# A change to a kernel

A Trainium2 kernel in raw Bass. Each change is traced through the code before it is run; then its result is given, and at the end why.

## The inputs

From the reference program:

~~~python
D_MODEL = 1024
BATCH = 1
SEQ = 256
DEPTH = 2
CHUNK = 64
N_A_LAYERS = DEPTH // 2
N_B_LAYERS = DEPTH - N_A_LAYERS
MIX_WIDTH = D_MODEL
MEM_TOKENS = 256
MEM_HEADS = 4
MEM_WIDTH = D_MODEL // 4
MEM_HEAD_DIM = MEM_WIDTH // MEM_HEADS
A_WIDTH = MIX_WIDTH - MEM_WIDTH
A_HEADS = 4
A_HEAD_DIM = A_WIDTH // A_HEADS
A_CONV = 4
B_HEAD_DIM = 64
B_HEADS = A_WIDTH // B_HEAD_DIM
B_WIDTH = B_HEADS * B_HEAD_DIM
BAND_CHUNKS = 9
BAND = BAND_CHUNKS * CHUNK
KV_PAD = BAND - CHUNK
MAX_REL = 128
REL_SIZE = MAX_REL + CHUNK
D_FF = ((8 * D_MODEL // 3 + 127) // 128) * 128
FFN_CONV = 3
A_IN = 4 * A_WIDTH + 2 * A_HEADS + MEM_WIDTH
B_IN = B_WIDTH + MEM_WIDTH
EPS = 1e-6
GRID_W = 64
CTX_LEN = 256
NA_HEADS = 8
NA_HEAD_DIM = 64
NA_WIDTH = NA_HEADS * NA_HEAD_DIM
NA_KH = 8
NA_KW = 16
HG_HEADS = 4
HG_KEY_DIM = 128
HG_VAL_DIM = 128
HG_KEY = HG_HEADS * HG_KEY_DIM
HG_VAL = HG_HEADS * HG_VAL_DIM
HG_CHUNK = 32
D_FF_2 = 2816
CONV_W = 3
N_EVEN = (DEPTH + 1) // 2
N_ODD = DEPTH // 2
def setup_inputs(seed=0):
    out = dict(first_inputs(seed))
    for name, value in second_inputs(seed + 1).items():
        if name != "x":
            out[name + "_2"] = value
    return out
def setup_inputs(seed=0):
    import zlib
    import numpy as np
    out = dict(_drawn_inputs(seed))
    spreads = {}
    factors = {'a_conv_b': 6.293,
     'ffn_conv_b': 3.687,
     'norm_mix_w_2': 4.556,
     'norm_ffn_w_2': 5.873,
     'na_rpb_2': 8.0,
     'hg_lb_logits_2': 8.0,
     'hg_norm_w_2': 8.0,
     'od_conv_b_2': 64.0,
     'ffn_conv_b_2': 8.0,
     'final_norm_w_2': 8.228}
    for name, (base, spread) in spreads.items():
        noise = np.random.default_rng([zlib.crc32(name.encode()), seed]).standard_normal(out[name].shape)
        drawn = base * np.exp(spread * noise) if base else spread * noise
        out[name] = __import__('jax').numpy.asarray(drawn.astype(out[name].dtype))
    for name, factor in factors.items():
        out[name] = (out[name] * factor).astype(out[name].dtype)
    return out
~~~

## The kernel

This version passes the check below. Parts that the changes do not touch are left out, as marked.

~~~python
import concourse.bass as bass
from concourse import mybir
from contextlib import ExitStack
FP = mybir.dt.float32
FR = mybir.dt.float32r
U32 = mybir.dt.uint32
ACT = mybir.ActivationFunctionType
ALU = mybir.AluOpType
AXX = mybir.AxisListType.X
P = 128
D = 1024
KB = D // P
T = 256
EPS = 1e-6
FF = 2816
NI = FF // 256
RING = 3
# ... lines 18 to 20 left out
HGH = 4
CH = 32
NCH = T // CH
STREAM = [
    ("mk0", 1, "fm", "ctx"), ("mv0", 1, "tm", "ctx"), ("mk1", 1, "fm", "ctx"), ("mv1", 1, "tm", "ctx"),
    ("a_qk", 6, "fm", "lat"), ("a_v", 3, "tm", "lat"), ("a_o", 3, "fm", "lat"), ("a_qm", 1, "fm", "lat"),
    ("ada_a", 8, "ada", None), ("a_out", 4, "fm", "mix"), ("ffn0", 3 * NI, "ffn", "lat"),
    ("kv_k", 3, "fm", "lat"), ("kv_v", 3, "tm", "lat"), ("b_q", 3, "fm", "lat"), ("b_qm", 1, "fm", "lat"),
    ("ada_b", 16, "ada", None), ("b_out", 4, "fm", "mix"), ("ffn1", 3 * NI, "ffn", "lat"),
    ("e_ff", 2, "fm2", "both"), ("e_fb", 2, "fm2", "both"), ("e_hi", 2, "tm2", "both"),
    ("e_hq", 2, "fm", "lat"), ("e_hg", 2, "fm", "lat"), ("ada_h", 24, "ada", None),
    ("e_nq", 2, "fm", "lat"), ("e_nk", 2, "fm2", "both"), ("e_nv", 2, "tm2", "both"),
# ... lines 33 to 35 left out
class Job:
    def __init__(self, unit, kind, half, src, number, banked):
        self.unit, self.kind, self.half, self.src = unit, kind, half, src
        self.number, self.banked = number, banked
def plan():
    jobs, unit, number, banked, last, ada, seen = {}, 0, 0, 0, [], {}, 0
    for name, units, kind, src in STREAM:
        out = []
        if kind == "ada":
            ada[name] = seen
            seen += units
        for u in range(units):
            for half in range(2 if kind.endswith("2") else 1):
                fills = kind != "ada" and not (kind == "ffn" and ffn_kind(u) == "down")
                out.append(Job(unit + u, kind, half, src, number, banked if fills else None))
                number += 1
                banked += fills
            last.append(number)
        jobs[name] = out
        unit += units
    return jobs, unit, last, ada
def ffn_kind(u):
    if u < 2:
# ... lines 59 to 65 stand in the diff
               ("fin_w2", 8), ("a_conv", 60), ("a_head", 6), ("ffn_conv", 4 * NI * 8), ("od_conv", 32),
               ("ada_b", 96), ("hg_lb", 16), ("hg_w", 4), ("cc", 16), ("gate_b", 8)]:
    VECS[_n] = (_at, _w)
    _at += _w
# ... lines 70 to 76 stand in the diff
HCONS = {"m_f": (0, T), "m_b": (T, T), "scan_f": (512, 512), "scan_b": (1024, 512)}
def build(nc, io, out):
    JN = JOBS
    with ExitStack() as ctx:
# ... lines 81 to 84 left out
        raw = [sb(f"raw{i}", [P, 2048]) for i in range(RING)]
        whi = [sb(f"whi{i}", [P, 2048], FR) for i in range(RING)]
        wlo = [sb(f"wlo{i}", [P, 2048], FR) for i in range(RING)]
# ... lines 88 to 99 left out
        lb = sb("lb", [P, 4, 2, HGH])
# ... lines 101 to 103 left out
        sc_hl = sb("sc_hl", [P, KB, 4], FR)
        mod = sb("mod", [P, 2, 48, 2])
# ... lines 106 to 108 left out
        def area(at, *shape):
            n = 1
            for s in shape:
                n *= s
            assert at + n <= arena_floats, (at, n)
            a = arena[:, at:at + n]
            if len(shape) == 1:
                return a
            if len(shape) == 2:
                return a.rearrange("p (a b) -> p a b", b=shape[1])
            return a.rearrange("p (a b c) -> p a b c", b=shape[1], c=shape[2])
# ... lines 120 to 157 left out
        hf = [area(0, HGH, 512), area(2048, HGH, 512)]
        hv = area(4096, 4, 512)
        hq = area(6144, HGH, T)
        hg = area(7168, HGH, T)
# ... lines 162 to 179 left out
        def vc(name, c=0, n=1):
            at = VECS[name][0] + c
            return vec[:, at:at + n]
        def cn(name):
            if name in HCONS:
                return idle(*HCONS[name])
            at, w = CONS[name]
            return con[:, at:at + w]
        def psum(name):
            return ctx.enter_context(nc.psum_tensor(name, [P, 512], FP))
        L = [psum("L0"), psum("L1")]
        Dn = [psum(f"D{i}") for i in range(4)]
# ... lines 192 to 197 stand in the diff
                        t=bufs[1], q=q[pr:pr + 64, h // 2, qb * P:qb * P + P], k=k(slice(pr, pr + 64), h // 2, w))
        def memory_tiles(layer, q):
            return [tile(h, qb, q, lambda p, c, w: mkv[p, layer, 0, c * T:c * T + w], T,
                         [mkv[:, layer, 1, kb * 256 + h * 64:kb * 256 + h * 64 + 64] for kb in range(2)],
# ... lines 202 to 213 left out
        raw_full = [sem(f"raw_full{i}") for i in range(RING)]
        unit_hi, unit_lo = sem("unit_hi"), sem("unit_lo")
        job_done, job_evac = sem("job_done"), sem("job_evac")
# ... lines 217 to 223 stand in the diff
            "ml_post", "ml_rv", "ml_rs", "ml_h", "mix_hi_done", "mix_lo_done", "ffn_act", "hdh_done", "hdl_done", "down_done",
            "at_sc", "at_max", "at_exp", "at_nrm", "at_tp", "at_pt", "at_o", "bias_ready", "hgf_sig", "hgq_silu",
            "lb_in", "lb_exp", "hg_fg", "hg_g", "hg_b", "hg_bd", "hg_e", "hg_kd", "hg_att", "hg_kdt",
            "hg_am", "hg_u", "hg_st", "hg_o", "hg_sq", "hg_ss", "hg_rv", "hg_rs", "hg_h", "od_h")}
        MIX = {"ml": 2, "memA": 4, "B": 12, "hg": 16, "na": 20, "od": 24}
# ... lines 229 to 232 left out
        def evacuated(name):
            j = JOBS[name][0]
            return j.banked
        def finished(name):
            return JOBS[name][-1].number + 1
        block = ctx.enter_context(nc.Block())
        @block.sync
        def _(sp):
            for v in range(RING):
                sp.dma_start(raw[v][:], io["units"][v]).then_inc(raw_full[v], 16)
            whole = NU // RING
            with sp.Fori(1, whole) as g:
                for r in range(RING):
                    sp.wait_ge(unit_lo, RING * g + (r + 1 - RING))
                    sp.dma_start(raw[r][:], io["units"][bass.ds(RING * g + r, 1)].rearrange("a p n -> (a p) n")) \
                        .then_inc(raw_full[r], 16)
            for v in range(whole * RING, NU):
                sp.wait_ge(unit_lo, v - RING + 1)
                sp.dma_start(raw[v % RING][:], io["units"][v]).then_inc(raw_full[v % RING], 16)
            for k in range(KB):
                sp.wait_ge(R["t_done"], KB * N_FINAL + k + 1)
# ... lines 254 to 256 left out
        def _(gp):
            def windows(ap, pattern):
                return bass.AP(tensor=ap.tensor, offset=ap.offset, ap=pattern)
            def lo(j):
# ... lines 261 to 263 left out
                nc.gpsimd.tensor_tensor(wlo[v % RING][:], raw[v % RING][:], whi[v % RING][:].bitcast(FP),
                                        ALU.subtract).then_inc(unit_lo, 1)
            nc.gpsimd.memset(ones[:], 1.0).then_inc(R["ones_set"], 1)
            gp.wait_ge(ld["con"], 16)
            for h in range(MH):
                gp.wait_ge(R["ml_e"], h + 1)
                for c in (0, T):
                    nc.gpsimd.tensor_tensor(m_e[:, c:c + P], m_e[:, c:c + P], cn("causal"), ALU.mult) \
                        .then_inc(R["ml_mask"], 1)
                for j in JOBS["ada_a"][2 * h:2 * h + 2]:
                    lo(j)
            gp.wait_ge(R["rs_done"], 3)
# ... lines 276 to 281 left out
            for j in JOBS["ada_b"]:
# ... lines 283 to 287 left out
            for j in JOBS["ada_h"]:
# ... lines 289 to 291 left out
                for h in range(8):
                    gp.dma_start(nbias[64 - 64 * half:128 - 64 * half, 6 * h:6 * h + 6, :],
                                 windows(io["nax"][h, 1 - half, 0:64], [[1, 64], [127, 6], [1, 64]])) \
                        .then_inc(ld["nbias"], 16)
# ... lines 296 to 309 stand in the diff
                for n, j in enumerate(JOBS[name]):
                    upto(j.unit + 2)
                    if after:
                        act.wait_ge(job_evac, j.banked + 1)
                        after(n, j)
            def square(src, i):
                A.activation(sq[:, 2 * i:2 * i + 2, :], src[:, 2 * i:2 * i + 2, :], ACT.Square) \
                    .then_inc(R["sq_done"], 1)
            def root():
                stats[0] += 1
                act.wait_ge(R["rv_done"], stats[0])
                A.activation(rs[:], var[:], ACT.Sqrt).then_inc(R["rs_done"], 1)
# ... lines 322 to 326 left out
            def apply(shift=None, col=0, before=None):
                base = KB * applied[0]
                applied[0] += 1
                if before:
                    act.wait_ge(job_done, before)
                for k in range(KB):
                    act.wait_ge(R["t_done"], base + k + 1)
                    dst = h_hi[:, k, col:col + T]
                    if shift is None:
                        A.activation(dst, t[:, k, :], ACT.Copy).then_inc(R["h_hi_done"], 1)
                    else:
                        A.activation(dst, t[:, k, :], ACT.Identity, bias=shift(k)).then_inc(R["h_hi_done"], 1)
            def ffn_parts(n):
                return lambda i: (R["x_ready"], 4 * n + i + 1)
            def attention(tl, t0, g0, ahead=False):
                n = len(tl)
                for i in range(n + 5):
                    if i < n:
# ... lines 345 to 348 left out
                        A.activation(a["p"][g % 3][:, 0:a["w"]], SB_[g % 3][:, 0:a["w"]], ACT.Exp,
                                     bias=small[g % 3][:, 0:1], accum_out=small[g % 3][:, 1:2]) \
                            .then_inc(R["at_exp"], 1)
                    if 0 <= i - 2 < n:
# ... lines 353 to 356 left out
                        A.activation(a["t"][g % 2][:, 0:a["w"]], PT_[g % 2][:, 0:a["w"]], ACT.Copy) \
                            .then_inc(R["at_pt"], 1)
                    if i >= 4 and (i - 4) % 4 == 3:
                        gg = (i - 4) // 4
                        act.wait_ge(R["at_o"], t0 + i - 3)
# ... lines 362 to 367 stand in the diff
                def wh(r, i):
                    s = (u0 + r) % RING
                    act.wait_ge(raw_full[s], i * 16 + 16 * ((u0 + r) // RING + 1))
                    act.wait_ge(job_done, i * 3 + (j0 + r - RING + 1))
                    A.activation(whi[s][:], raw[s][:], ACT.Copy).then_inc(unit_hi, 1)
                def gate(i):
                    act.wait_ge(job_evac, i * 2 + (b0 + 1))
                    A.activation(f_s, f_y, func).then_inc(R["ffn_act"], 1)
                def hidden(i, down):
                    act.wait_ge(job_evac, i * 2 + (b0 + 2))
                    if down is not None:
                        act.wait_ge(job_done, down)
                    A.activation(hd_hi[:], f_h, ACT.Copy).then_inc(R["hdh_done"], 1)
                upto(u0 + 2)
                gate(0)
                upto(u0 + 3)
                hidden(0, None)
                upto(u0 + 4)
                gate(1)
                upto(u0 + 5)
                upto(u0 + 6)
# ... lines 389 to 395 left out
                made[0] = u0 + 3 * (NI - 1) + 1
                i = NI - 1
                upto(u0 + 3 * i + 1)
                gate(i)
                upto(u0 + 3 * i + 2)
                upto(u0 + 3 * i + 3)
# ... lines 402 to 408 left out
            A.activation(h_hi[:, :, T:512], t[:], ACT.Copy).then_inc(R["ctx_hi"], 1)
# ... lines 410 to 414 left out
            A.activation(sc[:].rearrange("p k n -> p (k n)"), vc("cc", 0, 16), ACT.Silu).then_inc(R["cc_ready"], 1)
            act.wait_ge(R["cc_ready"], 1)
            A.activation(sc_hl[:, :, 0:2], sc[:], ACT.Copy).then_inc(R["sc_hi"], 1)
# ... lines 418 to 423 left out
            def q_silu(n, j):
                dst = (aq if n < 3 else ak)[:, 2 * (n % 3):2 * (n % 3) + 2, :]
                A.activation(dst, m_y[n % 2], ACT.Silu).then_inc(R["q_silu"], 1)
            def o_sig(n, j):
                dst = ao[:, 2 * n:2 * n + 2, :]
                A.activation(dst, dst, ACT.Sigmoid).then_inc(R["o_sig"], 1)
            jobs("a_qk", q_silu)
            act.wait_ge(R["gate_in"], 1)
            A.activation(g_row[0:4, 2, :], g_row[0:4, 2, :], ACT.Exp).then_inc(R["gate_e"], 1)
            act.wait_ge(R["gate_e"], 1)
            A.activation(g_row[0:4, 2, :], g_row[0:4, 2, :], ACT.Ln, bias=1.0).then_inc(R["gate_l"], 1)
            jobs("a_v")
            act.wait_ge(R["row_ready"], 1)
            A.activation(g_row[0:4, 5, :], g_row[0:4, 5, :], ACT.Exp, scale=-1.0).then_inc(R["em_exp"], 1)
            jobs("a_o", o_sig)
            jobs("a_qm")
            for h in range(MH + 1):
                if h < MH:
# ... lines 442 to 444 left out
                    A.activation(m_e, m_arg, ACT.Exp).then_inc(R["ml_e"], 1)
                if h:
                    _, _, pr = pieces(h - 1)
                    act.wait_ge(R["ml_num"], h)
                    if h > 1:
                        act.wait_ge(R["ml_ss"], h - 1)
                    A.activation(m_sq[:, 0, :], Dn[2][:, 0:T], ACT.Square).then_inc(R["ml_sq"], 1)
# ... lines 452 to 457 stand in the diff
                act.wait_ge(R["ml_h"], 4 * i + 4)
                A.activation(mix_hi[:, 3 * i:3 * i + 3, :], m_hm[:, 3 * i:3 * i + 3, :], ACT.Copy) \
                    .then_inc(R["mix_hi_done"], 1)
# ... lines 461 to 466 left out
            apply(before=finished("ffn0"))
            jobs("kv_k")
            jobs("kv_v")
            apply(before=finished("kv_v"))
# ... lines 471 to 478 left out
            applied[0] += 1
            stat(ctxx, lambda i: (ld["ctx"], 16))
            act.wait_ge(R["mod_ready"], 1)
            apply(lambda k: mod[:, 0, k, 1:2], T)
            stat(x, lambda i: (R["t_done"], KB * 5 + 2 * i + 2))
            apply(lambda k: mod[:, 0, k, 0:1])
            def f_sig(d):
                def run(n, j):
                    A.activation(hf[d][:, n, :], hf[d][:, n, :], ACT.Sigmoid).then_inc(R["hgf_sig"], 1)
                return run
            def hq_silu(dst):
                def run(n, j):
                    A.activation(dst[:, 2 * n:2 * n + 2, :], dst[:, 2 * n:2 * n + 2, :], ACT.Silu) \
# ... lines 492 to 499 left out
            A.activation(lb[:, 0:2], lb[:, 0:2], ACT.Exp).then_inc(R["lb_exp"], 1)
            ada0 = JOBS["ada_h"][0].unit
            for e in range(2 * HGH + 2):
                s = e % 2
                if e < 2 * HGH:
                    act.wait_ge(R["hg_fg"], e + 1)
                    A.activation(s_b[s], s_fg[s], ACT.Ln).then_inc(R["hg_g"], 1)
                if 0 < e <= 2 * HGH:
                    act.wait_ge(R["hg_att"], e)
                    A.activation(s_kt.rearrange("p a b -> p (a b)"), Dn[1][:], ACT.Copy).then_inc(R["hg_kdt"], 1)
                if 0 < e < 2 * HGH:
                    upto(ada0 + 3 * e)
                if e < 2 * HGH:
                    act.wait_ge(R["hg_b"], e + 1)
                    if e > 1:
                        act.wait_ge(R["hg_o"], e - 1)
                    A.activation(s_q[s], s_b[s][:, 0:T], ACT.Exp).then_inc(R["hg_e"], 1)
                    A.activation(s_k[s], s_b[s][:, 0:T], ACT.Exp, scale=-1.0).then_inc(R["hg_e"], 1)
                    ends = s_b[s][:, CH - 1:T:CH] if s == 0 else s_b[s][:, 0:T:CH]
                    A.activation(s_dec[s][:], ends, ACT.Exp).then_inc(R["hg_e"], 1)
                    act.wait_ge(R["hg_bd"], e + 1)
                    A.activation(s_bd[s], s_bd[s], ACT.Exp).then_inc(R["hg_e"], 1)
                    if e:
                        upto(ada0 + 3 * e + 1)
                if e >= 2 and e % 2 == 0:
                    h = e // 2 - 1
                    act.wait_ge(R["hg_o"], e)
                    A.activation(hf[0][:, h, 0:T], L[h % 2][:, 0:T], ACT.Square).then_inc(R["hg_sq"], 1)
                if e >= 3 and e % 2 == 1:
                    h = (e - 3) // 2
                    act.wait_ge(R["hg_rv"], h + 1)
                    A.activation(rs[:], var[:], ACT.Sqrt).then_inc(R["hg_rs"], 1)
                    act.wait_ge(R["hg_h"], h + 1)
                    A.activation(mix_hi[:, 4 + h, :], hf[0][:, h, T:512], ACT.Copy).then_inc(R["mix_hi_done"], 1)
# ... lines 534 to 539 stand in the diff
            attention(T_N, len(T_A) + len(T_B), 10)
            jobs("e_out", lambda n, j: square(x, n))
            root()
            apply(lambda k: mod[:, 0, 24 + k, 0:1])
# ... lines 544 to 546 left out
            apply(lambda k: mod[:, 1, k, 0:1])
            jobs("o_b")
            def o_round(n, j):
                if n % 2:
                    act.wait_ge(R["od_h"], n // 2 + 1)
                    A.activation(mix_hi[:, n - 1:n + 1, :], ocv, ACT.Copy).then_inc(R["mix_hi_done"], 1)
# ... lines 553 to 555 left out
            apply(lambda k: mod[:, 1, 24 + k, 0:1])
# ... lines 557 to 559 left out
        def _(dve):
            V = nc.vector
            steps, made, stats, applied, rounded = [0], [0], [0], [0], [0]
            def step(ins):
                ins.then_inc(dve_step, 1)
                steps[0] = steps[0] + 1
            def sync():
                dve.wait_ge(dve_step, steps[0])
            def lo(v):
                dve.wait_ge(unit_hi, v + 1)
                V.tensor_tensor(wlo[v % RING][:], raw[v % RING][:], whi[v % RING][:].bitcast(FP), ALU.subtract) \
                    .then_inc(unit_lo, 1)
            def upto(v):
                while made[0] <= min(v, NU - 1) and made[0] not in ADA_UNITS:
                    lo(made[0])
                    made[0] += 1
            def past_ada(name):
                assert made[0] == JOBS[name][0].unit
                made[0] = JOBS[name][-1].unit + 1
                dve.wait_ge(unit_lo, made[0])
# ... lines 580 to 582 left out
            def jobs(name, evac, after={}):
                for n, j in enumerate(JOBS[name]):
                    upto(j.unit + 2)
                    dve.wait_ge(job_done, j.number + 1)
# ... lines 587 to 591 left out
            def stat(dim=D):
                dve.wait_ge(R["ss_done"], stats[0] + 1)
# ... lines 594 to 596 left out
                V.reciprocal(var[:], var[:]).then_inc(R["rv_done"], 1)
            def apply(g, src=None, dst=None, shift=None, col=0, before=None, to_h=True):
                src = x if src is None else src
                dst = t if dst is None else dst
                dve.wait_ge(R["rs_done"], stats[0])
                if before:
                    dve.wait_ge(job_done, before)
                for k in range(KB + 1):
                    if k < KB:
                        V.scalar_tensor_tensor(dst[:, k, :], src[:, k, :], g(k), rs[:], ALU.mult, ALU.mult) \
                            .then_inc(R["t_done"], 1)
                    if to_h and k:
                        q = k - 1
                        dve.wait_ge(R["h_hi_done"], rounded[0] + q + 1)
# ... lines 611 to 664 left out
            def ffn(name, f, offsets, gate=None):
                j0, u0, b0 = JOBS[name][0].number, JOBS[name][0].unit, JOBS[name][0].banked
                at = VECS["ffn_conv"][0] + 8 * NI * f
                g_bank, u_bank = L[b0 % 2], L[(b0 + 1) % 2]
                def wl(r, i):
                    s = (u0 + r) % RING
                    dve.wait_ge(unit_hi, i * 3 + (u0 + r + 1))
                    V.tensor_tensor(wlo[s][:], raw[s][:], whi[s][:].bitcast(FP), ALU.subtract).then_inc(unit_lo, 1)
# ... lines 673 to 677 left out
                def convolve(i, g_job):
                    dve.wait_ge(job_done, g_job + 1)
                    conv(f_y, pair(g_bank[:]), [tap(i, n) for n in range(3)], tap(i, 3), offsets) \
                        .then_inc(job_evac, 1)
                def multiply(i, u_job):
                    dve.wait_ge(job_done, u_job + 1)
# ... lines 684 to 718 left out
                for n in range(4):
                    if n < 3:
                        dve.wait_ge(R["down_done"], 3 * f + n + 1)
                    else:
                        dve.wait_ge(job_done, finished(name))
                    if gate is None:
                        dst = x[:, 2 * n:2 * n + 2, :]
                        V.tensor_tensor(dst, dst, pair(Dn[n][:]), ALU.add).then_inc(R["x_ready"], 1)
# ... lines 727 to 736 left out
            dve.wait_ge(R["ctx_hi"], 1)
            V.tensor_tensor(h_lo[:, :, T:512], t[:], h_hi[:, :, T:512].bitcast(FP), ALU.subtract) \
                .then_inc(R["ctx_lo"], 1)
            upto(1)
            dve.wait_ge(R["sc_hi"], 1)
            V.tensor_tensor(sc_hl[:, :, 2:4], sc[:], sc_hl[:, :, 0:2].bitcast(FP), ALU.subtract) \
                .then_inc(R["sc_lo"], 1)
# ... lines 744 to 751 left out
            def qk_conv(n, j, b):
                if n >= 2:
                    dve.wait_ge(R["q_silu"], n - 1)
                at = VECS["a_conv"][0] + 10 * n
# ... lines 756 to 852 left out
            attention(T_A, 0, 0, MIX["ml"], "ada_a")
# ... lines 854 to 858 left out
            apply(lambda k: vc("kv_g", k), before=finished("ffn0"))
            jobs("kv_k", lambda n, j, b: V.tensor_copy(bk[:, 2 * n:2 * n + 2, :], pair(b[:])))
            jobs("kv_v", lambda n, j, b: V.tensor_copy(bv[:, :, 256 * n:256 * n + 256], pair(b[:])))
            apply(lambda k: vc("mix_g", KB + k), before=finished("kv_v"))
# ... lines 863 to 867 left out
            attention(T_B, len(T_A), 2, MIX["memA"], "ada_b")
            residual("b_out")
            stat()
# ... lines 871 to 882 stand in the diff
                                                 vc(name, at, KB), ALU.add, ALU.mult)
                    if n == len(gains) - 1:
                        ins.then_inc(R["mod_ready"], 1)
                    else:
                        step(ins)
                dve.wait_ge(R["mod_ready"], layer + 1)
# ... lines 889 to 892 left out
            apply(lambda k: gain[:, 0, k:k + 1], src=ctxx, shift=lambda k: mod[:, 0, k, 1:2], col=T)
            stat()
            dve.wait_ge(R["h_lo_done"], rounded[0])
            apply(lambda k: gain[:, 1, k:k + 1], shift=lambda k: mod[:, 0, k, 0:1])
# ... lines 897 to 908 left out
            step(V.tensor_tensor(lb[:, 3], lb[:, 0], lb[:, 1], ALU.add))
# ... lines 910 to 914 left out
            step(V.tensor_scalar(lb[:, 3], lb[:, 2], -1.0, 1.0, ALU.mult, ALU.add))
# ... lines 916 to 919 left out
            dve.wait_ge(R["hgf_sig"], 2 * HGH)
# ... lines 921 to 928 left out
            def forget(e):
                h, d = e // 2, e % 2
                V.tensor_scalar(s_fg[d], hf[d][:, h, :], lb[:, 3, d, h:h + 1], lb[:, 2, d, h:h + 1],
                                ALU.mult, ALU.add).then_inc(R["hg_fg"], 1)
# ... lines 933 to 1015 left out
            V.tensor_tensor(nbias, nbias, cn("na").unsqueeze(1).to_broadcast([P, 48, 64]), ALU.add) \
# ... lines 1017 to 1029 left out
            def short_conv(n):
                dve.wait_ge(job_evac, JOBS["o_cu"][2 * n + 1].banked + 1)
                at = VECS["od_conv"][0] + 8 * n
                if n:
                    dve.wait_ge(R["mix_lo_done"], MIX["na"] + n)
# ... lines 1035 to 1038 left out
                dve.wait_ge(R["mix_hi_done"], MIX["na"] + n + 1)
                V.tensor_tensor(mix_lo[:, 2 * n:2 * n + 2, :], ocv, mix_hi[:, 2 * n:2 * n + 2, :].bitcast(FP),
                                ALU.subtract).then_inc(R["mix_lo_done"], 1)
            for n, j in enumerate(JOBS["o_cu"]):
                upto(j.unit + 2)
                dve.wait_ge(job_done, j.number + 1)
# ... lines 1045 to 1055 left out
        def _(pe):
            mm = nc.tensor.matmul
            stats, h_in = [0], [0]
            def mm3(dst, w, h, start, stop):
                for n, (a, b) in enumerate(((0, 0), (0, 1), (1, 0))):
                    ins = mm(dst, w[a], h[b], start=start and n == 0, stop=stop and n == 2, skip_group_check=True)
                return ins
            def job(j, first=False, h_base=None):
                s = j.unit % RING
                w = [r[s][:].rearrange("p (k n) -> p k n", n=256) for r in (whi, wlo)]
                rows = (mix_hi, mix_lo) if j.src == "mix" else (h_hi, h_lo)
                c0, cw = {"lat": (0, T), "mix": (0, T), "ctx": (T, T), "both": (0, 512)}[j.src]
                pe.wait_ge(unit_lo, j.unit + 1)
# ... lines 1069 to 1071 left out
                for part in range(1 if j.kind == "fm2" else 2):
                    for k in range(KB):
                        if first and part == 0 and h_base is not None:
# ... lines 1075 to 1083 left out
                        else:
                            dst = b[:, part * 256:part * 256 + 256]
                            at = (c0 if j.kind == "tm" else j.half * T) + part * P
                            W = [q[:, k, at:at + P] for q in rows]
                            H = [q[:, k, :] for q in w]
                        ins = mm3(dst, W, H, k == 0, k == KB - 1)
                ins.then_inc(job_done, 1)
            def jobs(name, fresh=False, after={}):
                for n, j in enumerate(JOBS[name]):
                    job(j, n == 0, h_in[0] if fresh else None)
                    if n == 0 and fresh:
# ... lines 1095 to 1110 stand in the diff
                for k in (2 * i, 2 * i + 1):
                    ins = mm(N0[:, 0:T], ones[:, 0:P], sq[:, k, :], start=k == 0, stop=k == KB - 1)
                if i == 3:
                    ins.then_inc(R["ss_done"], 1)
                    stats[0] += 1
# ... lines 1116 to 1122 left out
            def attention(tl, t0, g0, mixbase, ada=None):
                n = len(tl)
                for i in range(n + 3):
                    if i < n:
# ... lines 1127 to 1130 left out
                        ins = mm(b[:, 0:a["w"]], a["q"], a["k"], start=True, stop=a["bias"] is None)
                        if a["bias"] is not None:
                            ins = mm(b[:, 0:a["nb"]], cn("flip"), a["bias"], start=False, stop=True)
                        ins.then_inc(R["at_sc"], 1)
                    if 0 <= i - 2 < n:
# ... lines 1136 to 1139 left out
                        for kb in range(a["w"] // P):
                            ins = nc.tensor.transpose(PT_[g % 2][:, kb * P:kb * P + P],
                                                      a["p"][g % 3][:, kb * P:kb * P + P], ident)
                        ins.then_inc(R["at_tp"], 1)
                    if i >= 3:
# ... lines 1145 to 1151 left out
                        for kb, v in enumerate(a["v"]):
                            ins = mm(dst, v, a["t"][g % 2][:, kb * P:kb * P + P], start=kb == 0,
                                     stop=kb == len(a["v"]) - 1)
# ... lines 1155 to 1160 stand in the diff
                def chunk(r, i, which):
                    s = (u0 + r) % RING
                    pe.wait_ge(unit_lo, i * 3 + (u0 + r + 1))
                    pe.wait_ge(job_evac, i * 2 + (b0 + which - 1))
                    b = L[(b0 + which) % 2]
                    w = [q[s][:].rearrange("p (k n) -> p k n", n=256) for q in (whi, wlo)]
# ... lines 1167 to 1170 left out
                    ins.then_inc(job_done, 1)
                def down(r, i, first=False):
                    s = (u0 + r) % RING
                    pe.wait_ge(unit_lo, i * 3 + (u0 + r + 1))
                    pe.wait_ge(R["hdl_done"], i + f * NI)
                    w = [q[s][:].rearrange("p (k n) -> p k n", n=D) for q in (whi, wlo)]
# ... lines 1177 to 1182 left out
                    ins.then_inc(job_done, 1)
                def last_down():
                    s = (u0 + 3 * NI - 1) % RING
                    pe.wait_ge(unit_lo, u0 + 3 * NI)
                    pe.wait_ge(R["hdl_done"], NI * (f + 1))
                    w = [q[s][:].rearrange("p (k n) -> p k n", n=D) for q in (whi, wlo)]
# ... lines 1189 to 1195 left out
                    ins.then_inc(job_done, 1)
# ... lines 1197 to 1211 left out
            pe.wait_ge(R["ctx_lo"], 1)
            jobs("mk0")
            pe.wait_ge(R["ones_set"], 1)
# ... lines 1215 to 1235 left out
            for tb in range(2):
                ins = nc.tensor.transpose(N0[:, 4 * tb:4 * tb + 4], g_row[0:4, 0, tb * P:tb * P + P],
                                          ident[0:4, 0:4])
# ... lines 1239 to 1241 left out
            def scores(h):
# ... lines 1243 to 1245 left out
                mm(Dn[1][:, 0:T], sel, g_row[0:4, 4, :], start=True, stop=True)
                mm(Dn[1][:, T:512], sel, g_row[0:4, 5, :], start=True, stop=True)
                for sb_, (c, w) in enumerate(((0, T), (T, P))):
                    q0 = T - w
                    mm(Dn[0][:, c:c + w], ak[:, full, sb_ * P:sb_ * P + P], aq[:, full, q0:T],
                       start=True, stop=False)
                    ins = mm(Dn[0][:, c:c + w], ak[hp, half, sb_ * P:sb_ * P + P], aq[hp, half, q0:T],
                             start=False, stop=True)
                ins.then_inc(R["ml_s"], 1)
            def weighted(dst, lhs):
                mm(dst, lhs(0), m_p[:, 0:T], start=True, stop=False)
                return mm(dst[:, P:T], lhs(1), m_p[:, T:T + P], start=False, stop=True)
            pe.wait_ge(R["em_ready"], 1)
            pe.wait_ge(R["q_silu"], 6)
            pe.wait_ge(R["sc_lo"], 1)
            scores(0)
            for h in range(MH):
# ... lines 1263 to 1266 left out
                    scores(h + 1)
                if h:
                    pe.wait_ge(R["ml_post"], h)
# ... lines 1270 to 1280 stand in the diff
            pe.wait_ge(R["mix_lo_done"], MIX["memA"])
            residual("a_out")
            ffn("ffn0", 0)
# ... lines 1284 to 1289 left out
            attention(T_B, len(T_A), 2, MIX["memA"], "ada_b")
# ... lines 1291 to 1303 left out
            def head_sums(h):
                pe.wait_ge(R["hg_sq"], h + 1)
                mm(N0[:, 0:T], ones[:, 0:P], hf[0][:, h, 0:T], start=True, stop=True).then_inc(R["hg_ss"], 1)
            for e in range(2 * HGH):
                h, d = e // 2, e % 2
                pe.wait_ge(R["hg_kd"], e + 1)
                for tb in range(2):
                    mm(Dn[0][:, tb * P:tb * P + P], s_k[d][:, tb * P:tb * P + P], s_q[d][:, tb * P:tb * P + P],
                       start=True, stop=True)
                for b in range(4):
                    ins = nc.tensor.transpose(Dn[1][:, b * P:b * P + P], s_bd[d][:, b * P:b * P + P], ident)
                ins.then_inc(R["hg_att"], 1)
                modulate("ada_h", 3 * e)
# ... lines 1317 to 1319 left out
                for tb in range(2):
                    mm(Dn[1][:, 0:P], s_kt[:, 2 + tb, :], hv[:, 2 + tb, h * P:h * P + P], start=tb == 0,
                       stop=tb == 1)
                for tb in range(2):
                    ins = mm(Dn[2 + tb][:], s_kt[:, tb, :], s_vb[:, tb, :], start=True, stop=True)
                ins.then_inc(R["hg_u"], 1)
                modulate("ada_h", 3 * e + 1)
# ... lines 1327 to 1330 left out
                for tb in range(2):
                    mm(L[h % 2][:, tb * P:tb * P + P], hv[:, tb, h * P:h * P + P], s_am[d][:, tb * P:tb * P + P],
                       start=d == 0 and tb == 0, stop=False, skip_group_check=True)
                for c in range(NCH):
                    ins = mm(L[h % 2][:, c * CH:c * CH + CH], s_st[:, c, :], s_q[d][:, c * CH:c * CH + CH],
                             start=False, stop=d == 1 and c == NCH - 1, skip_group_check=True)
# ... lines 1337 to 1342 stand in the diff
            jobs("e_nv")
            pe.wait_ge(job_evac, evacuated("e_out"))
            pe.wait_ge(R["bias_ready"], 3)
            attention(T_N, len(T_A) + len(T_B), 10, MIX["hg"])
            pe.wait_ge(R["mix_lo_done"], MIX["na"])
# ... lines 1348 to 1354 left out
def kernel(**inputs):
    import numpy as np
    import concourse.bacc as bacc
    from concourse.bass_utils import run_bass_kernel_spmd as run
    a = {k: np.asarray(v) for k, v in inputs.items()}
    def rows(m):
        return np.ascontiguousarray(m.T.reshape(KB, P, -1).transpose(1, 0, 2))
    def cols(v):
        v = v.reshape(v.shape[:-1] + (-1, P))
        return np.moveaxis(v, -1, 0)
# ... lines 1365 to 1367 left out
    def ffn_units(first, second, down):
# ... lines 1369 to 1373 left out
        return np.stack(out + [d[NI - 1]])
# ... lines 1375 to 1378 left out
    ada = [units(a["ada_w_2"][l]) for l in range(2)]
# ... lines 1380 to 1391 left out
    def taps(w, b, order):
        return np.concatenate([cols(w[list(order)]).transpose(0, 2, 1), cols(b)[:, :, None]], axis=2)
# ... lines 1394 to 1396 left out
    parts = {
# ... lines 1398 to 1402 left out
        "ffn_conv": np.stack(ffn_taps, 1),
        "od_conv": taps(a["od_conv_w_2"][0], a["od_conv_b_2"][0], CENTRED),
        "ada_b": cols(a["ada_b_2"]), "hg_lb": cols(a["hg_lb_logits_2"]), "hg_w": cols(a["hg_norm_w_2"][0]),
        "cc": cols(np.stack([a["c_2"][0], a["c_ctx_2"]])).transpose(0, 2, 1),
        "gate_b": np.broadcast_to(a["a_gate_b"][0], (P, 8)),
    }
    vecs = np.concatenate([parts[n].reshape(P, -1) for n in VECS], axis=1)
    i = np.arange(P)
    q, k = i[:, None], i[None, :]
    same = (q // CH) == (k // CH)
    f32 = np.float32
    scan_f, scan_b = np.ones((P, 512), f32), np.ones((P, 512), f32)
# ... lines 1415 to 1419 left out
    start = np.clip(c - 8, 0, 48)[:, None]
    cc = np.arange(64)[None, :]
    consts = {
# ... lines 1423 to 1428 stand in the diff
    hcons = np.concatenate([consts[n] for n in HCONS], axis=1)
    relx = np.pad(a["b_rel_bias"][0][:, ::-1], ((0, 0), (127, 193)), mode="edge")
    nax = np.pad(a["na_rpb_2"][0][:, 4:11, :], ((0, 0), (0, 0), (48, 48)))
    arrays = {
        "x": rows(a["x"][0]), "mem": rows(a["mem"][0]), "ctx": rows(a["ctx_2"][0]),
        "vecs": vecs, "cons": cons, "gate": wa[:, 3072:3080].reshape(KB, P, 8).transpose(1, 0, 2),
        "units": np.concatenate(stream), "hcons": hcons, "relx": relx, "nax": nax,
# ... lines 1436 to 1438 left out
    for n in arrays:
        arrays[n] = np.ascontiguousarray(arrays[n])
# ... lines 1441 to 1446 left out
~~~

## The check

Each version is built for the chip and then run in the instruction-level simulator with its race detector on. The run must end, and the outputs must be finite and agree with the reference within bounds. A version can fail by a data race, a semaphore race, a deadlock, NaN or inf, wrong values, a read of memory that it has not written, or a refusal by the build. The simulator fills memory that was never written with NaN and refuses most reads of bytes that still belong to an earlier tile.

## Change 1, to the kernel above

~~~diff
--- before.py
+++ after.py
@@ -59,7 +59,8 @@
         return ("g", "u")[u]
     return ("g", "u", "down")[(u - 2) % 3] if u < 3 * NI - 1 else "down"
 JOBS, NU, LAST, ADA = plan()
-ADA_UNITS = {j.unit for n in ADA for j in JOBS[n]}
+MODS = [(n, j) for n in ADA for j in JOBS[n]]
+ADA_UNITS = {j.unit for _, j in MODS}
 VECS = {}
 _at = 0
 for _n, _w in [("mix_g", 16), ("ffn_g", 16), ("kv_g", 8), ("fin_g", 8), ("mix_w2", 16), ("ffn_w2", 16),
@@ -70,7 +71,7 @@
 NVEC = _at
 CONS = {}
 _at = 0
-for _n, _w in [("ident", 128), ("flip", 128), ("causal", 128), ("row4", 4), ("na", 64)]:
+for _n, _w in [("ident", 128), ("flip", 128), ("causal", 128), ("row4", 4), ("fold", 2), ("na", 64)]:
     CONS[_n] = (_at, _w)
     _at += _w
 NCON = _at
@@ -192,6 +193,11 @@
         M0 = psum("M0")
         N0 = psum("N0")
         ident = cn("ident")
+        m_rows = M0[0:4, T:512]
+        spare = area(12960, 2 * P)
+        ada_row = {n: (spare[0:4, 0:P], spare[0:4, P:2 * P]) for n in ("ada_a", "ada_b")}
+        ada_row["ada_h"] = (area(14848, P)[0:4], cn("causal")[0:4])
+        m_cols = M0[:, 0:192].rearrange("p (a b) -> p a b", b=2)
         def tile(h, qb, q, k, w, v, mix, bufs, bias=None, nb=0):
             pr = (h % 2) * 64
             return dict(w=w, pr=pr, qb=qb, mix=mix + h // 2, bias=bias, nb=nb, v=v, p=bufs[0],
@@ -217,7 +223,7 @@
         out_done = sem("out_done")
         dve_step, act_step = sem("dve_step"), sem("act_step")
         R = {n: sem(n) for n in (
-            "ones_set", "cc_ready", "sc_hi", "sc_lo", "ctx_hi", "ctx_lo", "sq_done", "ss_done", "rv_done", "rs_done", "t_done",
+            "ones_set", "cc_ready", "sc_hi", "sc_lo", "ada_out", "ada_turned", "ctx_hi", "ctx_lo", "sq_done", "ss_done", "rv_done", "rs_done", "t_done",
             "h_hi_done", "h_lo_done", "x_ready", "mod_ready", "q_silu", "o_sig",
             "gate_tm", "gate_sum", "gate_T", "gate_in", "gate_e", "gate_l", "row_ready", "em_exp", "em_ready",
             "acol_T", "acol_ready", "ml_s", "ml_arg", "ml_e", "ml_mask", "ml_p", "ml_num", "ml_sq", "ml_ss",
@@ -296,14 +302,25 @@
         @block.scalar
         def _(act):
             A = nc.scalar
-            made, stats, applied, rounded = [0], [0], [0], [0]
+            made, stats, applied, copied = [0], [0], [0], [0]
             def hi(v):
                 act.wait_ge(raw_full[v % RING], 16 * (v // RING + 1))
                 if v >= RING:
                     act.wait_ge(job_done, LAST[v - RING])
                 A.activation(whi[v % RING][:], raw[v % RING][:], ACT.Copy).then_inc(unit_hi, 1)
+            def rows_out():
+                name, j = MODS[copied[0]]
+                act.wait_ge(job_done, j.number + 1)
+                if ADA[name] != copied[0]:
+                    act.wait_ge(R["ada_turned"], copied[0])
+                for c in range(2):
+                    A.activation(ada_row[name][c], m_rows[:, c * P:c * P + P], ACT.Copy) \
+                        .then_inc(R["ada_out"], 1)
+                copied[0] += 1
             def upto(v):
                 while made[0] <= min(v, NU - 1):
+                    if copied[0] < len(MODS) and made[0] - RING == MODS[copied[0]][1].unit:
+                        rows_out()
                     hi(made[0])
                     made[0] += 1
             def jobs(name, after=None):
@@ -362,6 +379,7 @@
                         A.activation(mix_hi[:, tl[i - 4]["mix"], :], OB[(g0 + gg) % 2][:, 0:T], ACT.Copy) \
                             .then_inc(R["mix_hi_done"], 1)
                     if ahead and i < n and i % 2:
+                        rows_out()
                         upto(made[0])
             def ffn(name, f, func):
                 j0, u0, b0 = JOBS[name][0].number, JOBS[name][0].unit, JOBS[name][0].banked
@@ -452,6 +470,7 @@
                     A.activation(m_sq[pr:pr + 64, 1, :], Dn[2][pr:pr + 64, T:512], ACT.Square) \
                         .then_inc(R["ml_sq"], 1)
                 upto(JOBS["ada_a"][0].unit + 2 * h + 1)
+            rows_out()
             act.wait_ge(R["ml_rv"], MH)
             A.activation(m_v, m_v, ACT.Sqrt).then_inc(R["ml_rs"], 1)
             for i in range(2):
@@ -534,6 +553,7 @@
                 if e < 2 * HGH:
                     upto(ada0 + 3 * e + 2)
             upto(made[0] + 1)
+            rows_out()
             jobs("e_nq")
             jobs("e_nk")
             jobs("e_nv")
@@ -871,12 +891,9 @@
             apply(lambda k: vc("ffn_g", KB + k))
             ffn("ffn1", 1, CAUSAL3)
             def modulation(layer, gains):
-                dve.wait_ge(job_done, finished(("ada_b", "ada_h")[layer]))
+                dve.wait_ge(R["ada_turned"], 24 * (layer + 1))
                 bias = vc("ada_b", 48 * layer, 48).unsqueeze(2).to_broadcast([P, 48, 2])
-                both = M0[:, 192 * layer:192 * layer + 192].rearrange("p (a b) -> p a b", b=4)
-                step(V.tensor_tensor(mod[:, layer, :, :], both[:, :, 0:2], bias, ALU.add))
-                sync()
-                step(V.tensor_tensor(mod[:, layer, :, :], both[:, :, 2:4], mod[:, layer, :, :], ALU.add))
+                step(V.tensor_tensor(mod[:, layer, :, :], m_cols[:, 48 * layer:48 * layer + 48, :], bias, ALU.add))
                 sync()
                 for n, (slot, blk, c, name, at) in enumerate(gains):
                     ins = V.scalar_tensor_tensor(gain[:, slot, :], mod[:, layer, blk:blk + KB, c], 1.0,
@@ -1095,16 +1112,22 @@
                         h_in[0] += KB
                     if n in after:
                         after[n]()
+            def turn(n):
+                pe.wait_ge(R["ada_out"], 2 * n + 2)
+                name = MODS[n][0]
+                for c in range(2):
+                    ins = mm(m_cols[:, 2 * n + c, :], ada_row[name][c], cn("fold")[0:4], start=True,
+                             stop=True)
+                ins.then_inc(R["ada_turned"], 1)
             def modulate(name, u):
                 v, n = JOBS[name][u].unit, ADA[name] + u
+                if u:
+                    turn(n - 1)
                 pe.wait_ge(unit_lo, v + 1)
-                for c in range(2):
-                    at = 4 * (2 * n + c)
-                    for k in range(KB):
-                        for q in (whi, wlo):
-                            w = q[v % RING][:, k * 256 + c * P:k * 256 + c * P + P]
-                            ins = mm(M0[:, at:at + 4], w, sc_hl[:, k, :], start=k == 0 and q is whi,
-                                     stop=k == KB - 1 and q is wlo, skip_group_check=True)
+                for k in range(KB):
+                    for q in (whi, wlo):
+                        ins = mm(m_rows, sc_hl[:, k, :], q[v % RING][:, k * 256:k * 256 + 256],
+                                 start=k == 0 and q is whi, stop=k == KB - 1 and q is wlo)
                 ins.then_inc(job_done, 1)
             def sums(i):
                 pe.wait_ge(R["sq_done"], 4 * stats[0] + i + 1)
@@ -1155,6 +1178,8 @@
                         ins.then_inc(R["at_o"], 1)
                     if ada and i < n and i % 2 == 0:
                         modulate(ada, i // 2)
+                if ada:
+                    turn(23)
             def ffn(name, f):
                 jl = JOBS[name]
                 j0, u0, b0 = jl[0].number, jl[0].unit, jl[0].banked
@@ -1270,11 +1295,12 @@
                 weighted(Dn[2][:, 0:T], lambda s: av[:, s, full * P:full * P + P])
                 weighted(Dn[2][hp, T:512], lambda s: av[:, s, half * P + pr:half * P + pr + 64])
                 weighted(Dn[3][:, 0:T], lambda s: ones[:, 0:P]).then_inc(R["ml_num"], 1)
-                modulate("ada_a", 2 * h)
                 pe.wait_ge(R["ml_sq"], 2 * h + 2)
                 mm(N0[:, 0:T], ones[:, 0:P], m_sq[:, 0, :], start=True, stop=False)
                 mm(N0[:, 0:T], ones[hp, 0:P], m_sq[hp, 1, :], start=False, stop=True).then_inc(R["ml_ss"], 1)
+                modulate("ada_a", 2 * h)
                 modulate("ada_a", 2 * h + 1)
+            turn(7)
             pe.wait_ge(R["mix_lo_done"], MIX["ml"])
             pe.wait_ge(job_evac, evacuated("a_out"))
             attention(T_A, 0, 0, MIX["ml"])
@@ -1337,6 +1363,7 @@
                 ins.then_inc(R["hg_o"], 1)
                 modulate("ada_h", 3 * e + 2)
             head_sums(HGH - 1)
+            turn(47)
             pe.wait_ge(R["mix_lo_done"], MIX["hg"])
             jobs("e_nq")
             jobs("e_nk")
@@ -1423,6 +1450,7 @@
         "ident": np.eye(P, dtype=f32), "flip": np.eye(P, dtype=f32)[::-1], "causal": (q <= k).astype(f32),
         "m_f": np.tile((same & (q <= k)).astype(f32), (1, 2)), "m_b": np.tile((same & (q >= k)).astype(f32), (1, 2)),
         "scan_f": scan_f, "scan_b": scan_b, "row4": (i[:, None] // CH == np.arange(4)[None]).astype(f32),
+        "fold": (np.minimum(i, 4)[:, None] % 2 == np.arange(2)[None]).astype(f32) * (i[:, None] < 4),
         "na": np.where((cc >= start) & (cc < start + 16), 0, NEG).astype(f32)[::-1],
     }
     cons = np.concatenate([consts[n] for n in CONS], axis=1)
~~~

### Trace

1. Hunks in order.
- `MODS` lists 48 (name, job) pairs: ada_a 0-7, ada_b 8-23, ada_h 24-47.
- `CONS` gains `fold`, 2 columns before `na`.
- Views: `m_rows` = M0[0:4, 256:512], `m_cols` = M0[:, 0:192], `ada_row` in arena floats 12960-13215, or 14848-14975 plus the `causal` rows for ada_h.
- Semaphores `ada_out` and `ada_turned` are added.
- ScalarE gains `rows_out`, called inside `upto`, in ahead-attention, after the mLSTM loop and after the hg loop.
- VectorE `modulation` waits on `ada_turned` and reads `m_cols` once.
- TensorE gains `turn`; `modulate` swaps its operands and calls `turn(n - 1)`. `turn(23)`, `turn(7)` and `turn(47)` close the three groups, and `modulate("ada_a", 2 * h)` moves below `ml_ss`.
- The host builds `fold`.

2. Arithmetic. `sc_hl[:, k, :]` is a [128,4] stationary operand and the weights are [128,256] moving, giving [4,256] in one bank. Rows are hi/input 0, hi/input 1, lo/input 0, lo/input 1. `fold` rows 0-3 are (1,0),(0,1),(1,0),(0,1), so the turn gives [128,2] with the hi and lo parts added. `fold` has shape (128,2), is float32, and sits in `CONS` order. For n=0 the columns are entries 0 and 1, and for n=23 entries 46 and 47, so layer 0 reads entries 0-47, all written. The values are right.

3. Can M0 collide? ScalarE reads `m_rows` after `job_done` of job n. TensorE's next M0 write is `turn(n)`, which waits `ada_out` at 2n+2, after both copies. The `m_rows` sum runs 16 matmuls with no turn among them, so a turn's start flag cannot clear bits in mid-sum. VectorE's layer 0 read waits 24 turns, and ada_h's first write follows `hg_kd`, which VectorE produces after `mod_ready`. Nothing overlaps on the printed lines.

4. Is `ada_row` overwritten too soon? Within a group `act.wait_ge(R["ada_turned"], copied[0])` holds n until turn n-1. At n=8 no such wait is made, but `job_done` of job 8 comes from a matmul issued after turn 7, and the Trainium skill's TensorE page states that matmuls start and complete in program order. Who else owns those arena floats is decided in left-out layout lines.

5. ada_a progress; let its first unit be a. `a_qm` leaves ScalarE with made = a+2.
- ScalarE h=1: the squares, then `upto(a+3)`: hi(a+2), then `rows_out` 0, which waits modulate 0. TensorE h=0 has passed `ml_sq` >= 2 by then, so modulate 0 runs, and `turn(0)` gets `ada_out` = 2.
- ScalarE h=2: `upto(a+5)` runs rows 1 and 2. Modulate 2 is in TensorE h=1 after `ml_sq` >= 4, already given in h=2.
- ScalarE h=4: rows 5 and 6; the extra call gives row 7, and `turn(7)` sees 16.
The move of `modulate(2h)` below `ml_sq` is what lets this run.

6. ada_b progress. TensorE modulates at i = 0, 2, ..., 30; ScalarE calls `rows_out` at i = 1, 3, ..., 31. With 32 tiles (8 mix blocks, two heads each, two query blocks) that is 16 each. Row 8 at i=1 waits a job issued at TensorE i=0. TensorE i=2 waits row 8 in `turn(8)`, given at the end of ScalarE i=1. Row 23 at i=31 satisfies `turn(23)` at 48. This section closes.

7. ada_h, first trips; let the first unit be z. `jobs` on e_hg runs `upto(z+1)`, so made = z+2. ScalarE e=0 ends with `upto(ada0 + 3 * e + 2)`: made = z+3, no rows.
- ScalarE e=1: after `hg_att` >= 1 and the kdt copy, `upto(z+3)` runs row 24. TensorE e=0 then passes `turn(24)` in modulate 1.
- Later in e=1, `upto(z+4)` runs row 25; `upto(z+5)` runs row 26, once modulate 2 is done. Modulate 2 needs `turn(25)`, already fed.

8. Middle trip: is ScalarE one trip behind TensorE, and does that hurt? The row of unit z+3e+1 comes in ScalarE trip e+1 through `upto(ada0 + 3 * e + 1)`, since `rows_out` fires only when made - 3 equals the unit. At e=3 TensorE's modulate 11 needs row 34 (unit z+10), given in ScalarE e=4 at made = z+13. Before that, ScalarE e=4 waits `hg_att` 4, `hg_b` 5, `hg_o` 3 and `hg_bd` 5. TensorE has issued `hg_o` 4 before that turn, so those TensorE signals are present. The position of `head_sums` for earlier heads is left out.

9. Last trip. ScalarE e=7 runs `upto(z+21)`, `upto(z+22)`, `upto(z+23)`; the last row is for unit z+20, n=44, so `ada_out` = 90 and made = z+24. At e=8 the `upto` calls are all off: `if 0 < e < 2 * HGH` is false, and both `if e < 2 * HGH` blocks are false. What e=8 does do is wait `hg_att` >= 8, copy to `s_kt`, and then `act.wait_ge(R["hg_o"], e)` with e = 8. Row 45 comes only from `upto(made[0] + 1)` after the loop.

10. TensorE e=7: `hg_att` reaches 8; `modulate("ada_h", 21)` turns 44 with `ada_out` >= 90, satisfied. After `hg_u` comes `modulate("ada_h", 3 * e + 1)`, u=22, n=46, which calls `turn(45)`: `pe.wait_ge(R["ada_out"], 92)`. `ins.then_inc(R["hg_o"], 1)` for e=7, the eighth increment, stands after this call. So TensorE needs row 45 before `hg_o` = 8, and ScalarE needs `hg_o` = 8 before row 45.

11. Could a left-out line break the circle? ScalarE's loop is printed whole from `for e` to `upto(made[0] + 1)`. An earlier line cannot have pushed made past z+24, because hi(z+24) waits job z+21, issued in TensorE e=7. `ada_out` is incremented only in `rows_out`. The old `modulate` had no wait on ScalarE's copies: unit z+22 needed only `unit_lo`, whose hi was made in ScalarE e=7, so the one-trip lag did no harm there.

12. Weighing. Operands, fold values, bank order and the first two groups hold on the printed lines. The cycle in ada_h's last trip has no schedule that avoids it: `turn(45)` waits for 92 with 90 given, while ScalarE sits at `hg_o` >= 8 with 7 given. The forecast is a deadlock at the end of the hg loop; the unseen arena overlap is only a possibility.

Verdict before the run: it deadlocks (chance of passing: 3 in 100).

### Result

The version deadlocked.

~~~text
DeadlockException: Deadlock detected!
simulate(): machine quiescent with 48 timeline(s) still parked — deadlock:
  core 0 I-12675: parked on SemWait { wait: SyncWait { sync_type: semaphore, id: 113, ant_name: Some("unit_lo"), wait_mode: sem_ge_reg, wait_value: None, wait_reg: Some("SP_tmp_62") }, receive_overhead_ns: 0 }
  core 0 I-1571: parked on SemWait { wait: SyncWait { sync_type: semaphore, id: 190, ant_name: Some("hg_o"), wait_mode: sem_ge_imm, wait_value: Some(8), wait_reg: None }, receive_overhead_ns: 8 }
  core 0 I-301: parked on SemWait { wait: SyncWait { sync_type: semaphore, id: 162, ant_name: Some("mix_lo_done"), wait_mode: sem_ge_imm, wait_value: Some(16), wait_reg: None }, receive_overhead_ns: 8 }
  core 0 I-3595: parked on SemWait { wait: SyncWait { sync_type: semaphore, id: 192, ant_name: Some("hg_ss"), wait_mode: sem_ge_imm, wait_value: Some(4), wait_reg: None }, receive_overhead_ns: 7 }
[cut]
~~~

## Trying a fix

Step 10 found it: the parked `hg_o` wait for 8 is ScalarE at e=8, while `turn(45)` needs `ada_out` at 92 before that increment. The repair must supply row 45 before that wait, and row 46 before `hg_rv`, since `head_sums(HGH - 1)` follows `turn(46)`.

~~~diff
--- before.py
+++ after.py
@@ -527,6 +527,6 @@
                     act.wait_ge(R["hg_att"], e)
                     A.activation(s_kt.rearrange("p a b -> p (a b)"), Dn[1][:], ACT.Copy).then_inc(R["hg_kdt"], 1)
-                if 0 < e < 2 * HGH:
-                    upto(ada0 + 3 * e)
+                if 0 < e <= 2 * HGH:
+                    upto(ada0 + 3 * e + (e == 2 * HGH))
                 if e < 2 * HGH:
                     act.wait_ge(R["hg_b"], e + 1)
@@ -553,5 +553,4 @@
                 if e < 2 * HGH:
                     upto(ada0 + 3 * e + 2)
-            upto(made[0] + 1)
             rows_out()
             jobs("e_nq")
~~~

At e=8 `upto(z+25)` emits rows 45 and 46 around hi(z+24) and hi(z+25); they wait only for jobs 45 and 46, both issued before the eighth `hg_o`. The two rounds after the loop move here, so the remaining call is row 47 and `copied` ends at 48. `turn(47)` then sees 96. The risk left is arena floats 14848-14975: a left-out buffer may overlap them late, as may a later fault never reached. Chance of passing: 80 in 100.

The patched version passed the check.

The passing run confirms that the cycle is gone and that nothing later deadlocks; no chip ran it. The patch cures the fault and keeps the change; it moves the two rounds from after the loop to before the last head's `hg_o` wait and square. Row 46 could also be copied between the `hg_o` and `hg_rv` waits. "they wait only for jobs 45 and 46" is false: `rows_out` also waits `ada_turned` 45 and 46, and `hi` waits `raw_full`.

## Why change 1 failed

A wait can be met only if its increment does not itself stand behind something the waiting engine has yet to issue. Both engines run their own streams in order, so ScalarE must copy row 45 before it waits for the eighth `hg_o`, and row 46 before it waits for the fourth `hg_rv`.

Before the change `modulate` waited only on `unit_lo`, so the late rounds held up nothing that stands before the eighth `hg_o`. The waits would hang a chip too; the Trainium skill's hang page names unsatisfiable semaphore waits as a cause (not run).

The trace in hindsight. The forecast of a deadlock was right, and steps 9 and 10 decided it.

Step 5 overclaims with "is what lets this run". In the old order `turn(1)` would need row 1, which ScalarE h=2 copies after `ml_num` 2 and `ml_ss` 1, both issued earlier by TensorE. The printed lines therefore show no need for the move, though nearby waits are left out.

Step 4's arena owners and step 8's `head_sums` position rest on left-out lines. The patched version keeps step 4's layout, so the check did not object to it.

To carry over. When a change makes one engine wait inside a loop for a copy that another engine makes a trip later, run the last trip and the drain trips by hand. Check that each final copy is issued before the copying engine waits for a signal that stands behind the new wait for that copy.
